# A change to a kernel

A Trainium2 kernel in raw Bass. Each change is traced through the code before it is run; then its result is given, and at the end why.

## The inputs

From the reference program:

~~~python
D_MODEL = 1024
BATCH = 1
SEQ = 512
DEPTH = 1
GDN_H = 4
GDN_DK = 128
GDN_DV = 128
GDN_W = GDN_H * GDN_DV
CONV_W = 4
CHUNK = 64
SB_H = 4
SB_D = 128
SB_W = SB_H * SB_D
Q_BLOCK = 128
MEM_H = 4
MEM_D = 128
MEM_W = MEM_H * MEM_D
N_MEM = 256
N_BRANCH = 3
D_FF = 4 * D_MODEL
EPS = 1e-6
IN_SIZES = (3 * GDN_W, GDN_W, GDN_H, GDN_H, 3 * SB_W, MEM_W, N_BRANCH * D_MODEL)
D_IN = sum(IN_SIZES)
kernel_name = "hybrid_gdn_stickbreak_memxattn_gated_merge"
_drawn_inputs = setup_inputs
def setup_inputs(seed: int = 0) -> dict:
    key = jax.random.key(seed)
    ks = jax.random.split(key, 24)
    f32 = jnp.float32
    nrm = lambda k, shape, scale: jax.random.normal(k, shape, f32) * scale
    gain = lambda k, n: 1.0 + 0.02 * jax.random.normal(k, (DEPTH, n), f32)
    dt = jnp.exp(jax.random.uniform(ks[5], (DEPTH, GDN_H), f32, np.log(1e-3), np.log(1e-1)))
    return {
        "x": nrm(ks[0], (BATCH, SEQ, D_MODEL), 1.0),
        "mem": nrm(ks[1], (BATCH, N_MEM, D_MODEL), 1.0),
        "norm1_g": gain(ks[2], D_MODEL),
        "w_in": nrm(ks[3], (DEPTH, D_MODEL, D_IN), D_MODEL ** -0.5),
        "conv_w": nrm(ks[4], (DEPTH, CONV_W, 3 * GDN_W), CONV_W ** -0.5),
        "a_log": jnp.log(jax.random.uniform(ks[6], (DEPTH, GDN_H), f32, 1.0, 16.0)),
        "dt_bias": jnp.log(jnp.expm1(dt)),
        "gdn_norm_g": gain(ks[7], GDN_DV),
        "sb_q_norm_g": gain(ks[8], SB_D),
        "sb_k_norm_g": gain(ks[9], SB_D),
        "mem_norm_g": gain(ks[10], D_MODEL),
        "w_mem_kv": nrm(ks[11], (DEPTH, D_MODEL, 2 * MEM_W), D_MODEL ** -0.5),
        "mem_q_norm_g": gain(ks[12], MEM_D),
        "mem_k_norm_g": gain(ks[13], MEM_D),
        "w_br_gdn": nrm(ks[14], (DEPTH, GDN_W, D_MODEL), GDN_W ** -0.5),
        "w_br_sb": nrm(ks[15], (DEPTH, SB_W, D_MODEL), SB_W ** -0.5),
        "w_br_mem": nrm(ks[16], (DEPTH, MEM_W, D_MODEL), MEM_W ** -0.5),
        "w_o": nrm(ks[17], (DEPTH, D_MODEL, D_MODEL), D_MODEL ** -0.5),
        "norm2_g": gain(ks[18], D_MODEL),
        "w_up": nrm(ks[19], (DEPTH, D_MODEL, D_FF), D_MODEL ** -0.5),
        "w_down": nrm(ks[20], (DEPTH, D_FF, D_MODEL), D_FF ** -0.5),
    }
def setup_inputs(seed=0):
    import zlib
    import numpy as np
    out = dict(_drawn_inputs(seed))
    spreads = {}
    factors = {'norm1_g': 4.036,
     'gdn_norm_g': 21.83,
     'sb_q_norm_g': 32.046,
     'sb_k_norm_g': 27.096,
     'mem_norm_g': 8.0,
     'mem_q_norm_g': 8.0,
     'mem_k_norm_g': 8.0,
     'norm2_g': 12.304}
    for name, (base, spread) in spreads.items():
        noise = np.random.default_rng([zlib.crc32(name.encode()), seed]).standard_normal(out[name].shape)
        drawn = base * np.exp(spread * noise) if base else spread * noise
        out[name] = __import__('jax').numpy.asarray(drawn.astype(out[name].dtype))
    for name, factor in factors.items():
        out[name] = (out[name] * factor).astype(out[name].dtype)
    return out
~~~

## The kernel

This version passes the check below. Parts that the changes do not touch are left out, as marked.

~~~python
import numpy as np
import concourse.bass as bass
from concourse import mybir
from contextlib import ExitStack
def hybrid_layer_kernel(nc, x, mem, norm1_g, w_in, conv_w, a_log, dt_bias, gdn_norm_g, sb_q_norm_g,
                        sb_k_norm_g, mem_norm_g, w_mem_kv, mem_q_norm_g, mem_k_norm_g, w_br_gdn,
                        w_br_sb, w_br_mem, w_o, norm2_g, w_up, w_down, out):
    F32, F32R, I32 = mybir.dt.float32, mybir.dt.float32r, mybir.dt.int32
    ALU, ACT, AX = mybir.AluOpType, mybir.ActivationFunctionType, mybir.AxisListType
    P = 128
    SEQ, D = x.shape[1], x.shape[2]
    N_MEM = mem.shape[1]
    H, DH, CHUNK = 4, 128, 64
    HW = H * DH
    EPS = 1e-6
    TT, KT = SEQ // P, D // P
    MT = N_MEM // P
    FF = w_up.shape[2]
    KU = 2
    KH = 4
    SLOTS = 4
    UW = 512
    QUARTERS = FF // D
    SCALE = float(DH) ** -0.5
    MASKED = -1e30
    CONV = conv_w.shape[1]
    C_GDN, C_Z = 0, 3 * HW
    C_AB = C_Z + HW
# ... lines 29 to 31 left out
    win = w_in[0].rearrange("(t p) n -> p t n", p=P)
    wkv = w_mem_kv[0].rearrange("(t p) n -> p t n", p=P)
    wbr = [w[0].rearrange("(t p) n -> p t n", p=P) for w in (w_br_sb, w_br_mem, w_br_gdn)]
    wo = w_o[0].rearrange("(t p) n -> p t n", p=P)
# ... lines 36 to 45 stand in the diff
    stage("sbv", 0, win, C_SB + 2 * HW, "AA", KT, TT, kt0=(0, KH))
    stage("memq", 0, win, C_MEMQ, "AA", KT, TT, kt0=(0, KH))
    stage("memk", 0, wkv, 0, "BB", KT, MT, kt0=(0, KH))
# ... lines 49 to 55 stand in the diff
    for br in range(3):
        for half in range(2):
            stage("gate", 2 * br + half, win, C_GATE + GATE_OF[br] * D + half * UW, "AA", KT, TT, kt0=(0, KH))
            stage("branch", 2 * br + half, wbr[br], half * UW, "B", H, TT, kt0=(BR_KT0[br],))
    for half in range(2):
# ... lines 61 to 70 stand in the diff
    LOOP_GROUPS = 4
    LOOP_UNITS = LOOP_GROUPS * GU
    LOOP_PIECES = LOOP_UNITS * TT
    TIMELINE = []
    placed = [0]
    def pieces_of(stage_name, i):
        return [n for n, p in enumerate(PIECES)
# ... lines 78 to 84 stand in the diff
    def dense_to(stage_name, i=0):
# ... lines 86 to 110 stand in the diff
        dense(5)
        step("sb_suffix", h)
        dense(4)
        step("sb_out", h)
        dense(2)
    dense_to("conv", 2)
    for part in (1, 0, 2):
# ... lines 118 to 127 stand in the diff
    for h in range(H):
        if h + 1 < H:
            step("mem_scores", h + 1)
        dense(2)
        step("mem_T", h)
        dense(2)
# ... lines 134 to 154 stand in the diff
            elif name == "gdn_oT":
                if t == 2:
                    assert placed[0] > max(pieces_of("branch", 1))
# ... lines 158 to 162 left out
    limit[0] = len(PIECES)
# ... lines 164 to 182 left out
    with ctx:
        def sb(name, shape, dt=F32):
            return ctx.enter_context(nc.sbuf_tensor(name, shape, dt))
        w_raw = sb("w_raw", [P, SLOTS, KU * UW])
        w_hi = sb("w_hi", [P, SLOTS, KU * UW], F32R)
# ... lines 188 to 192 left out
        slab_S = sb("slab_S", [P, 12, UW])
        slab_C = sb("slab_C", [P, 12, UW])
        slab_M = sb("slab_M", [P, 8, UW])
        slab_Z = sb("slab_Z", [P, TT, UW])
        work = sb("work", [P, 8, UW])
# ... lines 198 to 203 left out
        ident, neg_ones, tri_inc, tri_after, neg_tri, neg_big = (mats[:, i, :] for i in range(6))
        lvl = [mats[:, 6 + i, :] for i in range(6)]
        small = sb("small", [P, 440])
        used = [0]
# ... lines 208 to 220 stand in the diff
        beta = cols(TT * H).rearrange("p (t c) -> p t c", c=H)
        gcum = cols(TT * H).rearrange("p (t c) -> p t c", c=H)
        eg = cols(TT * H).rearrange("p (t c) -> p t c", c=H)
        e2 = cols(TT * H).rearrange("p (t c) -> p t c", c=H)
# ... lines 225 to 229 left out
        banks = [ctx.enter_context(nc.psum_tensor(f"sum{i}", [P, UW], F32)) for i in range(TT)]
        pa = [ctx.enter_context(nc.psum_tensor(f"mixer{i}", [P, UW], F32)) for i in range(4)]
        def heads_of(ap):
            return ap.rearrange("p (h d) -> p h d", h=H)
        def per_head(c):
            return c.unsqueeze(2).to_broadcast([P, H, DH])
# ... lines 236 to 244 stand in the diff
            sb_scored sb_abs sb_exp sb_ln sb_soft sb_summed sb_att sb_oT sb_hi sb_ready
            tanh_done silu_done qk_squared qk_summed qk_read factors_ready
# ... lines 247 to 253 left out
        S = {n: ctx.enter_context(nc.semaphore(n)) for n in names}
        raw_landed = [ctx.enter_context(nc.semaphore(f"raw_landed{i}")) for i in range(SLOTS)]
        bank_free = [ctx.enter_context(nc.semaphore(f"bank_free{i}")) for i in range(TT)]
        block = ctx.enter_context(nc.Block())
        def wait_emptied(eng, name, i, j):
            bank, use = EMPTIED[name, i, j]
            eng.wait_ge(bank_free[bank], use)
        def wait_mixed(eng, i, j):
            if i < 2:
                wait_emptied(eng, "branch", i, j)
            else:
# ... lines 265 to 270 stand in the diff
        def held(places, half, part, cols=slice(None)):
            buf, kt = places[half]
            return buf[:, part, kt:kt + KH, cols]
        HEADS = ([(sbq_T, t, g_sbq) for t in range(TT)] + [(sbk_T, t, g_sbk) for t in range(TT)] +
# ... lines 275 to 282 left out
        (g_kbg, g_decayed, g_lower, g_at, g_eg, g_state, g_Tt, g_T, g_X, g_C0, g_C1, g_wT, g_vnew, g_o,
         g_sq) = [heads_of(slab_M[:, i, :]) for i in range(8)] + [heads_of(work[:, i, :]) for i in range(7)]
        g_C = [g_C0, g_C1]
        def conv_tile(part, t):
# ... lines 287 to 293 stand in the diff
                sp.wait_ge(S["w_ready"], freed)
            sp.dma_start(w_raw[:, u % SLOTS, 0:kts * width].rearrange("p (t n) -> p t n", t=kts), src)\
              .then_inc(raw_landed[u % SLOTS], 16)
        @block.sync
        def _(sp):
# ... lines 299 to 311 stand in the diff
                    for t in range(TT):
                        sp.dma_start(norm_source(t), x[0, t * P:(t + 1) * P, :].rearrange("p (a n) -> p a n", a=2))\
                          .then_inc(S["x_again"], 16)
                load(sp, u, UNITS[u]["src"], u - SLOTS + 1)
            with sp.Fori(0, QUARTERS) as q:
                for n in range(LOOP_UNITS):
                    group, k = n // GU, KU * (n % GU)
                    if group < 2:
                        src = wup[:, k:k + KU, bass.ds(q * D + group * UW, UW)]
                    else:
                        src = wdown[:, bass.ds(q * KT + k, KU), (group - 2) * UW:(group - 1) * UW]
                    load(sp, NU + n, src, NU + n - SLOTS + 1 + q * LOOP_UNITS)
            for half in range(2):
                for t in range(TT):
                    sp.wait_ge(bank_free[t], BANK_USES[t] + (QUARTERS - 1) * LOOP_GROUPS + 3 + half)
                    sp.dma_start(out[0, t * P:(t + 1) * P, half * UW:(half + 1) * UW], slab_C[:, 2 * t + half, :])\
                      .then_inc(S["stored"], 16)
            sp.wait_ge(S["stored"], 16 * 2 * TT)
        @block.gpsimd
        def _(pool):
            sel = [0]
            def then(ins):
                sel[0] += 1
                ins.then_inc(S["masks_step"], 1)
                pool.wait_ge(S["masks_step"], sel[0])
            def blocks(dst, size, value):
                v = dst.rearrange("p (b s) -> p b s", s=size)
                then(pool.memset(dst, value))
                then(pool.affine_select(out=v, in_=v, compare_op=ALU.is_ge, fill=0.0, base=0,
                                        pattern=[[-size, P // size], [0, size]], channel_multiplier=1))
                then(pool.affine_select(out=v, in_=v, compare_op=ALU.is_ge, fill=0.0, base=size - 1,
                                        pattern=[[size, P // size], [0, size]], channel_multiplier=-1))
# ... lines 344 to 374 stand in the diff
        @block.tensor
        def _(pe):
# ... lines 377 to 381 left out
            def weights(slot, n, a, b):
                v = [w[:, slot, 0:n] for w in (w_hi, w_lo)]
                return [w[:, a:b] for w in v]
# ... lines 385 to 391 stand in the diff
                    pe.wait_ge(bank_free[p["bank"]], p["use"] - 1)
                if unit["stage"] == "sbq" and unit["first"]:
                    pe.wait_ge(S["act_ready"], 2 * (j + 1))
                if unit["stage"] == "memk" and p["opens_unit"]:
                    pe.wait_ge(S["act_ready"], 2 * (TT + MT))
                if unit["stage"] == "branch" and p["opens_unit"]:
                    pe.wait_ge(S[("sb_ready", "ms_ready", "g_ready")[unit["i"] // 2]], H)
# ... lines 399 to 407 stand in the diff
                        last = product(banks[p["bank"]][:, :], a, w, opens, closes)
                    else:
# ... lines 410 to 412 left out
            def four(dst, lhs, rhs, transpose=False):
                for h in range(H):
                    if transpose:
                        last = pe.transpose(dst[:, h, :], lhs[:, h, :], ident)
                    else:
                        last = pe.matmul(dst[:, h, :], lhs[:, h, :], rhs[:, h, :], start=True, stop=True)
                return last
            pe.wait_ge(S["ident_ready"], 1)
            for what, *i in TIMELINE:
                if what == "dense":
# ... lines 423 to 432 stand in the diff
                        for k in range(KH):
                            last = pe.transpose(pah[2 * (n % 2) + half][:, k, :], xn[:, half, k * P:(k + 1) * P], ident)
                        last.then_inc(S["norm_T_done"], 1)
                elif what == "heads_T":
                    m = i[0]
                    pe.wait_ge(S["head_scaled"], m + 1)
                    if m < 4:
# ... lines 440 to 446 stand in the diff
                    pe.wait_ge(S["masks_ready"], 1)
                    pe.wait_ge(S["head_ready"], 3 * TT + MT)
# ... lines 449 to 466 left out
                elif what == "sb_out":
                    h = i[0]
                    pe.wait_ge(S["sb_att"], 3 * (h + 1))
                    for j in range(TT):
                        wait_emptied(pe, "sbv", 0, j)
# ... lines 472 to 510 left out
                elif what == "mem_T":
# ... lines 512 to 518 left out
                    for m in range(MT):
                        for t in range(TT):
                            first = (t % 2) * N_MEM + m * P
# ... lines 522 to 531 left out
                elif what == "gdn_gram":
# ... lines 533 to 544 left out
                    four(pah[0], kT, kT).then_inc(S["g_grams"], 1)
# ... lines 546 to 550 left out
                elif what == "inv_T":
                    t = i[0]
                    pe.wait_ge(S["i_Tt"], 6 * t + 1)
                    four(pah[2], g_Tt, None, transpose=True).then_inc(S["i_T"], 1)
                elif what == "inv_X":
# ... lines 556 to 558 left out
                    four(pah[0], g_C[n % 2], g_T).then_inc(S["i_X"], 1)
                elif what == "inv_P":
                    t, n = i
                    pe.wait_ge(S["i_X_copied"], 5 * t + n + 1)
                    pe.wait_ge(S["i_Tt"], 6 * t + n + 1)
                    if n + 1 < len(LEVELS):
# ... lines 565 to 575 stand in the diff
                    pe.wait_ge(S["g_k_scaled"], t + 1)
                    four(pah[3], conv_tile(2, t), None, transpose=True).then_inc(S["g_vT_done"], 1)
                elif what == "gdn_uw":
                    t = i[0]
                    pe.wait_ge(S["i_Tt"], 6 * (t + 1))
                    pe.wait_ge(S["g_v_scaled"], t + 1)
                    four(pah[2], g_kbg, g_Tt).then_inc(S["g_uw"], 1)
# ... lines 583 to 604 left out
                elif what == "gdn_update":
# ... lines 606 to 613 left out
                        last = pe.matmul(pah[1][r, h, :], g_at[r, h, r], g_vnew[r, h, :], start=False, stop=True,
                                         skip_group_check=True)
# ... lines 616 to 622 stand in the diff
                    n = half * TT + t
                    wait_mixed(pe, 4 + half, t)
                    if n >= 4:
                        pe.wait_ge(S["mixT_ready"], n - 3)
                    else:
                        pe.wait_ge(S["g_ready"], TT)
# ... lines 629 to 642 left out
            with pe.Fori(0, QUARTERS) as q:
                for n in range(LOOP_UNITS):
# ... lines 645 to 648 left out
                    if group == 2:
                        pe.wait_ge(S["up_ready"], KU * (kp + 1) + q * KT)
                    for j in range(TT):
                        if kp == 0:
                            pe.wait_ge(bank_free[j], BANK_USES[j] + group + q * LOOP_GROUPS)
# ... lines 654 to 666 left out
        def _(act):
            at, order = [0], [0]
            def link(ins):
# ... lines 670 to 685 stand in the diff
                act.wait_ge(S["piece_done"], p["done"])
# ... lines 687 to 703 stand in the diff
                elif name == "ab":
                    act.activation(work[:, 6, :], src, ACT.Copy).then_inc(bank_free[bank], 1)
                elif name == "z":
                    act.activation(slab_Z[:, j, :], src, ACT.Tanh, scale=0.5).then_inc(S["z_tanh"], 1)
                elif name == "gate":
# ... lines 709 to 712 left out
                    act.activation(gate_t[:, j, :], src, ACT.Tanh, scale=0.5).then_inc(bank_free[bank], 1)
            def high_part(u, n, landed, freed):
                slot = u % SLOTS
                act.wait_ge(raw_landed[slot], landed)
                if freed is not None:
                    act.wait_ge(S["piece_done"], freed)
# ... lines 719 to 752 stand in the diff
                    dst, t, gain = HEADS[m]
                    if m == 0:
                        act.wait_ge(S["gain_scaled"], 1)
                    act.wait_ge(S["head_T_done"], m + 1)
                    act.activation(dst[:, :, t * P:(t + 1) * P], pah[m % 4], ACT.Copy, scale=gain)\
                       .then_inc(S["head_ready"], 1)
                elif what == "sb_scores":
# ... lines 760 to 765 left out
                    act.activation(sb_exps, sb_exps, ACT.Exp, scale=-1.0).then_inc(S["sb_exp"], 1)
# ... lines 767 to 788 left out
                elif what == "silu":
# ... lines 790 to 793 left out
                    act.activation(slab_S[:, n * H:(n + 1) * H, :], slab_C[:, part * H:(part + 1) * H, :], ACT.Tanh,
                                   scale=0.5).then_inc(S["tanh_done"], 1)
# ... lines 796 to 897 left out
            def quarter(q, units):
                ahead = SLOTS - 1
# ... lines 900 to 914 left out
        def _(dve):
            at, order = [0], [0]
            def link(ins):
                order[0] += 1
                ins.then_inc(S["dve_order"], 1)
                dve.wait_ge(S["dve_order"], order[0])
            def rsqrt(dst, src, mult, add, v=None, a=None, src_read=None):
                n = src.shape[1]
                if v is None:
                    v, a = nt_v[:, 0:n], nt_a[:, 0:n]
                link(dve.tensor_scalar(v, src, mult, add, ALU.mult, ALU.add))
                if src_read is not None:
                    dve.sem_inc(src_read, 1)
                link(dve.tensor_scalar(a.bitcast(I32), v.bitcast(I32), 1, None, ALU.logical_shift_right))
                link(dve.tensor_scalar(dst.bitcast(I32), a.bitcast(I32), -1.0, float(0x5F3759DF), ALU.mult, ALU.add))
                for _ in range(3):
                    link(dve.tensor_tensor(a, dst, dst, ALU.mult))
                    link(dve.scalar_tensor_tensor(out=a, in0=a, scalar=-0.5, in1=v, op0=ALU.mult, op1=ALU.mult))
                    link(dve.scalar_tensor_tensor(out=dst, in0=a, scalar=1.5, in1=dst, op0=ALU.add, op1=ALU.mult))
            def evacuate(p):
                unit, j, bank = UNITS[p["unit"]], p["j"], p["bank"]
                name, src = unit["stage"], banks[p["bank"]]
# ... lines 937 to 954 stand in the diff
                        ins = dve.scalar_tensor_tensor(out=y[:, tap:], in0=src[:, 0:SEQ - tap], scalar=w,
                                                       in1=y[:, tap:], op0=ALU.mult, op1=ALU.add)
                        if tap < CONV - 1:
                            link(ins)
                    ins.then_inc(bank_free[bank], 1)
                elif name == "z":
                    z = slab_Z[:, j, :]
                    dve.wait_ge(S["z_tanh"], j + 1)
                    dve.scalar_tensor_tensor(out=z, in0=z, scalar=1.0, in1=src[:, :], op0=ALU.add, op1=ALU.mult)\
                       .then_inc(bank_free[bank], 1)
                elif name == "branch":
                    mix = slab_S[:, 2 * j + unit["i"] % 2, :]
                    dve.wait_ge(S["piece_done"], p["done"])
                    wait_emptied(dve, "gate", unit["i"], j)
                    dst = mix if unit["i"] < 2 else gate_t[:, j, :]
                    ins = dve.scalar_tensor_tensor(out=dst, in0=gate_t[:, j, :], scalar=1.0, in1=src[:, :],
                                                   op0=ALU.add, op1=ALU.mult)
                    ins.then_inc(bank_free[bank], 1)
                    if unit["i"] >= 2:
                        dve.wait_ge(bank_free[bank], p["use"])
                        dve.tensor_tensor(mix, mix, gate_t[:, j, :], ALU.add).then_inc(S["mixed"], 1)
                elif name == "wo":
                    dve.wait_ge(S["piece_done"], p["done"])
                    dve.wait_ge(S["x_again"], 16 * TT)
# ... lines 979 to 987 stand in the diff
                        p = PIECES[at[0]]
                        at[0] += 1
# ... lines 990 to 1013 stand in the diff
                    h = i[0]
                    widths = ((0, SEQ), (1, SEQ - P), (2, SEQ - P))
# ... lines 1016 to 1022 left out
                elif what == "sb_out":
                    h = i[0]
                    dve.wait_ge(S["sb_hi"], h + 1)
                    dve.tensor_tensor(act_B[:, 1, h, :], pa[3][:, :], act_B[:, 0, h, :].bitcast(F32), ALU.subtract)\
# ... lines 1027 to 1032 stand in the diff
                    dve.wait_ge(S["ab_ln"], 1)
                    link(dve.scalar_tensor_tensor(out=glog, in0=tg, scalar=0.0, in1=gcum, op0=ALU.max, op1=ALU.add))
                    dve.scalar_tensor_tensor(out=glog, in0=glog, scalar=-1.0,
# ... lines 1036 to 1039 left out
                elif what == "decay_sums":
                    dve.wait_ge(S["decay_sums"], 1)
# ... lines 1042 to 1065 left out
                elif what == "mem_scores":
# ... lines 1067 to 1070 left out
                    top, total = mx[h % 2], rs[h % 2]
                    for n in range(TT // 2):
                        dve.reduce_max(total[:, 2 * n:2 * n + 2], pa[n][:, :].rearrange("p (t m) -> p t m", m=N_MEM),
                                       axis=AX.X).then_inc(S["ms_top"], 1)
# ... lines 1075 to 1086 left out
                elif what == "gdn_gram":
# ... lines 1088 to 1092 left out
                    for h in range(H):
                        ins = dve.tensor_scalar(g_decayed[:, h, :], pah[3][:, h, :], gcum[:, t, h:h + 1], 0.0,
# ... lines 1095 to 1097 left out
                    for h in range(H):
                        ins = dve.scalar_tensor_tensor(out=g_decayed[:, h, :], in0=g_decayed[:, h, :],
# ... lines 1100 to 1136 left out
                    dve.tensor_tensor(g_Tt, g_Tt, pah[1], ALU.subtract).then_inc(S["i_Tt"], 1)
# ... lines 1138 to 1154 left out
                    dve.tensor_tensor(z, g_o, z, ALU.mult).then_inc(S["g_o_scaled"], 1)
# ... lines 1156 to 1210 left out
def kernel(**inputs):
# ... lines 1212 to 1215 left out
    for name in _INS:
        a = np.ascontiguousarray(inputs[name])
        arrays[f"in_{name}"] = a
        args.append(nc.dram_tensor(f"in_{name}", a.shape, mybir.dt.from_np(a.dtype), kind="ExternalInput").ap())
    shape = arrays["in_x"].shape
    args.append(nc.dram_tensor("layer_out", shape, mybir.dt.float32, kind="ExternalOutput").ap())
    hybrid_layer_kernel(nc, *args)
    return run_bass_kernel_spmd(nc, [arrays], core_ids=[0]).results[0]["layer_out"]
~~~

## The check

Each version is built for the chip and then run in the instruction-level simulator with its race detector on. The run must end, and the outputs must be finite and agree with the reference within bounds. A version can fail by a data race, a semaphore race, a deadlock, NaN or inf, wrong values, a read of memory that it has not written, or a refusal by the build. The simulator fills memory that was never written with NaN and refuses most reads of bytes that still belong to an earlier tile. The race detector takes semaphore waits and drains, with what follows from them, as order. Queue order serves between TensorE's matmuls and transposes, except in the row-tile case below; on another engine it does not order a compute instruction's write after an earlier compute instruction's read, whatever the distance. It also counts as data races, when nothing orders them, two engines on one PSUM bank and 32-partition quadrant, reads included; two matmuls from different row tiles of one tiling mode into one bank and quadrant; and two Pool instructions in which different Q7 cores both read or both write the same 16 partitions, the cores being counted from each operand's start partition. A wait on an engine's compute instruction covers its earlier compute instructions. Most reads of SBUF or PSUM bytes last written under another tensor's name are refused, padding included.

## Change 1, to the kernel above

~~~diff
--- before.py
+++ after.py
@@ -36,10 +36,10 @@
     wup = w_up[0].rearrange("(t p) n -> p t n", p=P)
     wdown = w_down[0].rearrange("(t p) n -> p t n", p=P)
     UNITS = []
-    def stage(name, i, w, col, act, kts, tiles, kind="tok", bank0=0, kt0=(0, 0), width=UW):
-        for n, k in enumerate(range(0, kts, KU)):
-            UNITS.append(dict(stage=name, i=i, src=w[:, k:k + KU, col:col + width], act=act[k // KH], kt0=kt0[k // KH] + k % KH,
-                              first=n == 0, last=k + KU == kts, kind=kind,
+    def stage(name, i, w, col, act, kts, tiles, kind="tok", bank0=0, kt0=(0, 0), width=UW, ku=KU):
+        for n, k in enumerate(range(0, kts, ku)):
+            UNITS.append(dict(stage=name, i=i, src=w[:, k:k + ku, col:col + width], act=act[k // KH], kt0=kt0[k // KH] + k % KH,
+                              first=n == 0, last=k + ku == kts, kind=kind,
                               outs=[(bank0 + j, j) for j in range(tiles)]))
     stage("sbq", 0, win, C_SB, "AA", KT, TT, kt0=(0, KH))
     stage("sbk", 0, win, C_SB + HW, "AA", KT, TT, kt0=(0, KH))
@@ -49,7 +49,7 @@
     stage("memv", 0, wkv, HW, "BB", KT, MT, bank0=MT, kt0=(0, KH))
     for part in range(3):
         stage("conv", part, win, C_GDN + part * HW, "AA", KT, H, kind="chan", kt0=(0, KH))
-    stage("ab", 0, win, C_AB, "AA", KT, 1, kind="chan", kt0=(0, KH), width=P)
+    stage("ab", 0, win, C_AB, "AA", KT, 1, kind="chan", kt0=(0, KH), width=P, ku=KT)
     stage("z", 0, win, C_Z, "AA", KT, TT, kt0=(0, KH))
     GATE_OF = (1, 2, 0)
     BR_KT0 = (0, H, 0)
@@ -61,10 +61,15 @@
         stage("wo", half, wo, half * UW, "BA", KT, TT, kt0=(KH, 0))
     NU = len(UNITS)
     PIECES, BANK_USES = [], [0] * TT
-    for u, unit in enumerate(UNITS):
-        for n, (bank, j) in enumerate(unit["outs"]):
-            BANK_USES[bank] += unit["first"]
-            PIECES.append(dict(unit=u, bank=bank, j=j, opens_unit=n == 0, use=BANK_USES[bank], done=len(PIECES) + 1))
+    order = [(u, n) for n in range(TT) for u in range(2)]
+    order += [(u, n) for u in range(2, NU) for n in range(len(UNITS[u]["outs"]))]
+    for u, n in order:
+        unit = UNITS[u]
+        bank, j = unit["outs"][n]
+        BANK_USES[bank] += unit["first"]
+        ahead = {0: [-1, 0], 1: [], 2: [1, 2]}.get(u, [u]) if n == 0 else []
+        PIECES.append(dict(unit=u, bank=bank, j=j, opens_unit=n == 0, use=BANK_USES[bank], done=len(PIECES) + 1,
+                           ahead=ahead))
         unit["done"] = len(PIECES)
     EMPTIED = {(UNITS[p["unit"]]["stage"], UNITS[p["unit"]]["i"], p["j"]): (p["bank"], p["use"]) for p in PIECES}
     GU = KT // KU
@@ -78,7 +83,7 @@
                 if (UNITS[p["unit"]]["stage"], UNITS[p["unit"]]["i"]) == (stage_name, i)]
     limit = [min(pieces_of("branch", 4))]
     def dense(n):
-        n = min(n, limit[0] - placed[0])
+        n = max(0, min(n, limit[0] - placed[0]))
         placed[0] += n
         if n:
             TIMELINE.append(("dense", n))
@@ -86,25 +91,32 @@
         dense(max(pieces_of(stage_name, i)) + 1 - placed[0])
     def step(name, *i):
         TIMELINE.append((name, *i))
-    for i in range(TT):
-        step("norm", i)
-        if i:
-            step("norm_T", i - 1)
-    step("norm_T", TT - 1)
+    step("params")
+    step("norm", 0, 1)
+    step("norm_T", 0)
+    step("norm", 1, 2)
+    step("norm_T", 1)
+    dense(2)
+    step("norm", 2, 4)
+    step("norm_T", 2)
+    dense(2)
+    step("norm_T", 3)
+    dense(2 * TT)
+    step("norm", TT, TT + MT)
+    dense(3)
+    for i in range(TT, TT + MT):
+        step("norm_T", i)
+        dense(2)
     heads = 0
-    dense(TT * 2 + 2)
-    for i in range(TT, TT + MT):
-        step("norm", i)
-        dense(1)
-        step("norm_T", i)
-        dense(1)
-    for name, tiles in (("sbq", TT), ("sbk", TT), ("sbv", 0), ("memq", TT), ("memk", MT)):
+    dense_to("sbq")
+    for name, tiles, then in (("sbq", TT, "sbk"), ("sbk", TT, "sbv"), ("memq", TT, "memk"), ("memk", MT, "memv")):
         dense_to(name)
+        dense(4 if name == "memk" else 6)
         for _ in range(tiles):
-            if name == "sbq" or name == "sbk" or name == "memq":
-                dense(2)
             step("heads_T", heads)
+            dense(1 if then.startswith("mem") else 2)
             heads += 1
+        dense_to(then)
     dense_to("memv")
     for h in range(H):
         step("sb_scores", h)
@@ -118,10 +130,10 @@
         step("silu", part)
     dense_to("ab")
     step("decay_logits")
+    dense(3)
+    step("decay_sums")
     dense(2)
     step("qk_squares")
-    dense(1)
-    step("decay_sums")
     step("mem_scores", 0)
     dense(2)
     step("qk_norms")
@@ -134,21 +146,23 @@
         step("mem_out", h)
         dense(1)
     LEVELS = [2, 4, 8, 16, 32]
-    tile_steps = [(0, "gdn_gram"), (3, "gdn_out"), (4, "gdn_oT"), (4, "inv_T")]
-    for lv in range(len(LEVELS)):
-        tile_steps.append((2, "inv_X", lv))
+    tile_steps = [(1, "gdn_gram"), (1, "gdn_out"), (5, "inv_T"), (1, "inv_X", 0), (1, "gdn_oT"), (2, "inv_P", 0)]
+    for lv in range(1, len(LEVELS)):
+        tile_steps.append((1, "inv_X", lv))
         if lv == 1:
             tile_steps.append((0, "gdn_kT"))
         if lv == 2:
             tile_steps.append((0, "gdn_vT"))
-        tile_steps.append((2, "inv_P", lv))
-    tile_steps += [(3, "gdn_uw"), (2, "gdn_read", 0), (2, "gdn_update", 0), (2, "gdn_read", 1), (2, "gdn_update", 1)]
+        tile_steps.append((1, "inv_P", lv))
+    tile_steps += [(1, "gdn_uw"), (1.5, "gdn_read", 0), (1, "gdn_update", 0), (1.5, "gdn_read", 1),
+                   (1, "gdn_update", 1)]
+    after = [(1, "gdn_gram"), (0, "gdn_out"), (5, "gdn_oT")]
     start, paced = placed[0], 0
-    total = sum(TT * s[0] for s in tile_steps) + sum(s[0] for s in tile_steps[:3])
+    total = sum(TT * s[0] for s in tile_steps) + sum(s[0] for s in after)
     for t in range(TT + 1):
-        for weight, name, *i in tile_steps if t < TT else tile_steps[:3]:
+        for weight, name, *i in tile_steps if t < TT else after:
             paced += weight
-            dense(start + (limit[0] - start) * paced // total - placed[0])
+            dense(start + int((limit[0] - start) * paced / total + 1e-6) - placed[0])
             if name == "gdn_out":
                 if t:
                     step("gdn_out", t - 1)
@@ -208,13 +222,15 @@
         def cols(n):
             used[0] += n
             return small[:, used[0] - n:used[0]]
-        g1, g2, gm = cols(KT), cols(KT), cols(KT)
+        g1, gm, g2 = cols(KT), cols(KT), cols(KT)
         g_gdn, g_sbq, g_sbk, g_mq, g_mk = cols(1), cols(1), cols(1), cols(1), cols(1)
         conv_c = cols(CONV * 3 * H).rearrange("p (w c) -> p w c", w=CONV)
+        NPAR = used[0]
+        params = small[:, 0:NPAR]
         alog, dtb = cols(H), cols(H)
-        ssx, rsx, mlp_scale = cols(TT + MT + TT), cols(2), cols(TT)
-        nt_v, nt_a = cols(8), cols(8)
-        ssh, rsh = cols(2 * H), cols(2 * H)
+        ssx, rsx, mlp_scale = cols(TT + MT + TT), cols(TT + MT), cols(TT)
+        nt_v, nt_a = cols(TT * H), cols(TT * H)
+        ssh, rsh = cols(TT * H), cols(TT * H)
         ab = cols(TT * 2 * H).rearrange("p (t c) -> p t c", c=2 * H)
         tg = cols(TT * H).rearrange("p (t c) -> p t c", c=H)
         glog = cols(TT * H).rearrange("p (t c) -> p t c", c=H)
@@ -236,9 +252,9 @@
         def all_heads(m):
             return m.unsqueeze(1).to_broadcast([P, H, P])
         names = """w_high w_ready piece_done
-            par_small par_conv masks_step ident_ready masks_ready x_landed0 x_landed1 x_landed2 x_landed3 m_landed0 m_landed1
+            par_rows par_T_done par_decay params_ready masks_step ident_ready masks_ready x_landed0 x_landed1 x_landed2 x_landed3 m_landed0 m_landed1
             x_again stored
-            norm_ss norm_scaled norm_T_done norm_gained norm_hi act_ready
+            norm_ss norm_factor norm_scaled norm_T_done norm_gained norm_hi act_ready
             gain_scaled head_scaled head_T_done head_ready
             conv_tap ab_T_done ab_tok ab_exp ab_ln glog_ready
             decay_sums decay_exps decay_tok
@@ -265,6 +281,8 @@
                 eng.wait_ge(S["mixed"], TT * (i - 2) + j + 1)
         def norm_source(i):
             return slab_C[:, 2 * i:2 * i + 2, :]
+        def norm_gained(i, half):
+            return heads_of(work[:, 4 + 2 * (i % 2) + half, :])
         def norm_dest(i, half, part):
             buf, t = (act_A, i) if i < TT else (act_B, i - TT)
             return buf[:, part, KH * half:KH * half + KH, t * P:(t + 1) * P]
@@ -287,7 +305,7 @@
             return slab_C[:, part * H:(part + 1) * H, t * P:(t + 1) * P]
         pah = [heads_of(p[:, :]) for p in pa]
         def o_bank(t):
-            return pah[1] if t < TT - 1 else pah[3]
+            return pah[3]
         def load(sp, u, src, freed):
             kts, width = src.shape[1], src.shape[2]
             if freed is not None:
@@ -299,13 +317,15 @@
             for i in range(TT):
                 sp.dma_start(norm_source(i), x[0, i * P:(i + 1) * P, :].rearrange("p (a n) -> p a n", a=2))\
                   .then_inc(S[f"x_landed{i}"], 16)
-                if i < 2:
-                    load(sp, i, UNITS[i]["src"], None)
-            for u in range(2, SLOTS):
-                load(sp, u, UNITS[u]["src"], None)
+                if i:
+                    load(sp, i - 1, UNITS[i - 1]["src"], None)
+            load(sp, TT - 1, UNITS[TT - 1]["src"], None)
             for i in range(MT):
                 sp.dma_start(norm_source(TT + i), mem[0, i * P:(i + 1) * P, :].rearrange("p (a n) -> p a n", a=2))\
                   .then_inc(S[f"m_landed{i}"], 16)
+            with nc.allow_non_contiguous_dma(reason="small parameters"):
+                for dst, src in ((alog, a_log), (dtb, dt_bias)):
+                    sp.dma_start(dst, src[0].partition_broadcast(P)).then_inc(S["par_decay"], 16)
             for u in range(SLOTS, NU):
                 if UNITS[u]["stage"] == "branch" and UNITS[u]["first"] and UNITS[u]["i"] == 5:
                     sp.wait_ge(S["g_upd"], 2 * TT)
@@ -344,31 +364,40 @@
             def triangle(dst, base, step_p, step_f, fill=0.0):
                 then(pool.affine_select(out=dst, in_=dst, compare_op=ALU.is_ge, fill=fill, base=base,
                                         pattern=[[step_f, P]], channel_multiplier=step_p))
-            blocks(ident, 1, 1.0)
+            then(pool.memset(ident, 1.0))
+            triangle(ident, 0, 1, -1)
+            triangle(ident, 0, -1, 1)
             pool.sem_inc(S["ident_ready"], 1)
-            then(pool.memset(neg_ones, -1.0))
-            then(pool.memset(neg_tri, -1.0))
-            triangle(neg_tri, 0, 1, -1)
-            then(pool.memset(neg_big, 0.0))
-            triangle(neg_big, -1, -1, 1, fill=MASKED)
-            blocks(tri_inc, CHUNK, 1.0)
-            triangle(tri_inc, 0, -1, 1)
-            blocks(tri_after, CHUNK, 1.0)
-            triangle(tri_after, -1, 1, -1)
-            for n in range(6):
-                blocks(lvl[n], 2 << n, 1.0)
-            for n in range(5, 0, -1):
-                then(pool.tensor_tensor(lvl[n], lvl[n], lvl[n - 1], ALU.subtract))
-            for n in range(6):
-                triangle(lvl[n], -1, -1, 1)
-            pool.sem_inc(S["masks_ready"], 1)
+            def masks(n):
+                if n == 0:
+                    then(pool.memset(neg_ones, -1.0))
+                    then(pool.memset(neg_tri, -1.0))
+                    triangle(neg_tri, 0, 1, -1)
+                    then(pool.memset(neg_big, 0.0))
+                    triangle(neg_big, -1, -1, 1, fill=MASKED)
+                elif n == 1:
+                    blocks(tri_inc, CHUNK, 1.0)
+                    triangle(tri_inc, 0, -1, 1)
+                    blocks(tri_after, CHUNK, 1.0)
+                    triangle(tri_after, -1, 1, -1)
+                elif n < 8:
+                    blocks(lvl[n - 2], 2 << (n - 2), 1.0)
+                elif n == 8:
+                    for m in range(5, 0, -1):
+                        then(pool.tensor_tensor(lvl[m], lvl[m], lvl[m - 1], ALU.subtract))
+                elif n == 9:
+                    for m in range(6):
+                        triangle(lvl[m], -1, -1, 1)
+                    pool.sem_inc(S["masks_ready"], 1)
             def low_part(u, n, count):
                 slot = u % SLOTS
                 pool.wait_ge(S["w_high"], count)
                 pool.tensor_tensor(w_lo[:, slot, 0:n], w_raw[:, slot, 0:n], w_hi[:, slot, 0:n].bitcast(F32),
                                    ALU.subtract).then_inc(S["w_ready"], 1)
             for u, unit in enumerate(UNITS):
-                low_part(u, KU * unit["src"].shape[2], u + 1)
+                low_part(u, unit["src"].shape[1] * unit["src"].shape[2], u + 1)
+                if u >= SLOTS - 1:
+                    masks(u - SLOTS + 1)
             with pool.Fori(0, QUARTERS) as q:
                 for n in range(LOOP_UNITS):
                     low_part(NU + n, KU * UW, NU + n + 1 + q * LOOP_UNITS)
@@ -385,7 +414,7 @@
             def piece(p):
                 unit = UNITS[p["unit"]]
                 slot, j, act = p["unit"] % SLOTS, p["j"], ACTS[unit["act"]]
-                width = unit["src"].shape[2]
+                kts, width = unit["src"].shape[1], unit["src"].shape[2]
                 if p["opens_unit"]:
                     pe.wait_ge(S["w_ready"], p["unit"] + 1)
                 if unit["first"] and p["use"] > 1:
@@ -399,9 +428,9 @@
                 if unit["stage"] == "wo":
                     half = (unit["act"], unit["kt0"] // KH) != ("B", 1)
                     pe.wait_ge(S["mixT_ready"], half * TT + j + 1)
-                for k in range(KU):
-                    w = weights(slot, KU * width, k * width, (k + 1) * width)
-                    opens, closes = unit["first"] and k == 0, unit["last"] and k == KU - 1
+                for k in range(kts):
+                    w = weights(slot, kts * width, k * width, (k + 1) * width)
+                    opens, closes = unit["first"] and k == 0, unit["last"] and k == kts - 1
                     kt = unit["kt0"] + k
                     if unit["kind"] == "tok":
                         a = [act[:, part, kt, j * P:(j + 1) * P] for part in range(2)]
@@ -423,10 +452,16 @@
                     for _ in range(i[0]):
                         piece(PIECES[at[0]])
                         at[0] += 1
+                elif what == "params":
+                    pe.wait_ge(S["par_rows"], 16 * 9)
+                    pe.transpose(pa[3][:, 0:NPAR], work[0:NPAR, 3, 0:P], ident[0:NPAR, 0:NPAR])\
+                      .then_inc(S["par_T_done"], 1)
                 elif what == "norm_T":
                     n = i[0]
                     pe.wait_ge(S["norm_scaled"], n + 1)
-                    xn = work[:, 2 * (n % 2):2 * (n % 2) + 2, :]
+                    if n == 1:
+                        pe.wait_ge(S["params_ready"], 1)
+                    xn = norm_source(n)
                     for half in range(2):
                         if n >= 2:
                             pe.wait_ge(S["norm_gained"], 2 * (n - 2) + half + 1)
@@ -440,7 +475,7 @@
                         pe.wait_ge(S["norm_gained"], 2 * (TT + MT))
                     else:
                         pe.wait_ge(S["head_ready"], m - 3)
-                    four(pah[m % 4], heads_of(work[:, 6 + m % 2, :]), None, transpose=True)\
+                    four(pah[m % 4], heads_of(work[:, m % 4, :]), None, transpose=True)\
                         .then_inc(S["head_T_done"], 1)
                 elif what == "sb_scores":
                     h = i[0]
@@ -565,11 +600,11 @@
                         four(pah[2], g_Tt, g_X).then_inc(S["i_Pt"], 1)
                     if t and n == 0:
                         pe.wait_ge(S["g_o_scaled"], t)
-                        if t > 1:
-                            pe.wait_ge(S["g_ready"], t - 1)
                     four(pah[1], g_X, g_Tt).then_inc(S["i_P"], 1)
                 elif what == "gdn_kT":
                     t = i[0]
+                    if t > 1:
+                        pe.wait_ge(S["g_ready"], t - 1)
                     four(pah[3], conv_tile(1, t), None, transpose=True).then_inc(S["g_kT_done"], 1)
                 elif what == "gdn_vT":
                     t = i[0]
@@ -616,7 +651,11 @@
                     last.then_inc(S["g_o_sum"], 1)
                 elif what == "gdn_oT":
                     t = i[0]
-                    pe.wait_ge(S["g_o_scaled"], min(t + 2, TT))
+                    pe.wait_ge(S["g_o_scaled"], t + 1)
+                    if t < TT - 2:
+                        pe.wait_ge(S["i_Tt"], 6 * (t + 2) + 1)
+                    elif t == TT - 1:
+                        pe.wait_ge(S["g_ready"], TT - 1)
                     four(o_bank(t), heads_of(slab_Z[:, t, :]), None, transpose=True).then_inc(S["g_oT"], 1)
                 elif what == "mix_T":
                     half, t = i
@@ -670,16 +709,13 @@
                 order[0] += 1
                 ins.then_inc(S["act_order"], 1)
                 act.wait_ge(S["act_order"], order[0])
-            with nc.allow_non_contiguous_dma(reason="small parameters"):
-                for dst, src in ((g1, norm1_g), (gm, mem_norm_g), (g2, norm2_g)):
-                    act.dma_start(dst, src[0].rearrange("(t p) -> p t", p=P)).then_inc(S["par_small"], 16)
-                for dst, src in ((g_gdn, gdn_norm_g), (g_sbq, sb_q_norm_g), (g_sbk, sb_k_norm_g),
-                                 (g_mq, mem_q_norm_g), (g_mk, mem_k_norm_g)):
-                    act.dma_start(dst, src[0].rearrange("(p a) -> p a", a=1)).then_inc(S["par_small"], 16)
-                for dst, src in ((alog, a_log), (dtb, dt_bias)):
-                    act.dma_start(dst, src[0].partition_broadcast(P)).then_inc(S["par_small"], 16)
-                for w in range(CONV):
-                    act.dma_start(conv_c[:, w, :], conv_w[0, w].rearrange("(c p) -> p c", p=P)).then_inc(S["par_conv"], 16)
+            row = 0
+            for src in (norm1_g, mem_norm_g, norm2_g, gdn_norm_g, sb_q_norm_g, sb_k_norm_g, mem_q_norm_g,
+                        mem_k_norm_g, conv_w):
+                src = src[0].rearrange("w (c p) -> (w c) p", p=P) if src is conv_w else\
+                    src[0].rearrange("(t p) -> t p", p=P)
+                act.dma_start(work[row:row + src.shape[0], 3, 0:P], src).then_inc(S["par_rows"], 16)
+                row += src.shape[0]
             def evacuate(p):
                 unit, j, bank = UNITS[p["unit"]], p["j"], p["bank"]
                 name = unit["stage"]
@@ -687,17 +723,17 @@
                 src = banks[bank][:, :]
                 if name in HEAD_STAGE:
                     m = HEAD_STAGE[name] + j
-                    if m >= 2:
-                        act.wait_ge(S["head_scaled"], m - 1)
-                    act.activation(slab_Z[:, m % 2, :], src, ACT.Copy)
-                    act.activation(slab_Z[:, 2 + m % 2, :], src, ACT.Square).then_inc(bank_free[bank], 1)
+                    if m >= 4:
+                        act.wait_ge(S["head_T_done"], m - 3)
+                    else:
+                        act.wait_ge(S["params_ready"], 1)
+                    act.activation(work[:, m % 4, :], src, ACT.Copy)
+                    act.activation(slab_Z[:, m % 4, :], src, ACT.Square).then_inc(bank_free[bank], 1)
                 elif name == "sbv":
                     act.activation(sb_v[:, j, :], src, ACT.Copy).then_inc(bank_free[bank], 1)
                 elif name == "memv":
                     act.activation(mem_v[:, j, :], src, ACT.Copy).then_inc(bank_free[bank], 1)
                 elif name == "conv":
-                    if unit["i"] == 0 and j == 0:
-                        act.wait_ge(S["par_conv"], 16 * CONV)
                     act.activation(slab_C[:, unit["i"] * H + j, :], src, ACT.Copy,
                                    scale=conv_c[:, CONV - 1, unit["i"] * H + j:unit["i"] * H + j + 1])\
                        .then_inc(S["conv_tap"], 1)
@@ -719,34 +755,33 @@
                 act.activation(w_hi[:, slot, 0:n], w_raw[:, slot, 0:n], ACT.Copy).then_inc(S["w_high"], 1)
             def high_part_ahead(u):
                 u += SLOTS - 1
-                n = KU * UNITS[u]["src"].shape[2] if u < NU else KU * UW
+                n = UNITS[u]["src"].shape[1] * UNITS[u]["src"].shape[2] if u < NU else KU * UW
                 high_part(u, n, 16 * (u // SLOTS + 1), UNITS[u - SLOTS]["done"] if u >= SLOTS else None)
             for what, *i in TIMELINE:
                 if what == "dense":
                     for _ in range(i[0]):
                         p = PIECES[at[0]]
                         at[0] += 1
-                        if p["opens_unit"]:
-                            high_part_ahead(p["unit"])
+                        for u in p["ahead"]:
+                            high_part_ahead(u)
                         if UNITS[p["unit"]]["last"]:
                             evacuate(p)
                 elif what == "norm":
-                    n = i[0]
-                    if n < TT:
-                        act.wait_ge(S[f"x_landed{n}"], 16)
-                    else:
-                        act.wait_ge(S[f"m_landed{n - TT}"], 16)
-                    if n >= 2:
-                        act.wait_ge(S["norm_T_done"], 2 * (n - 1))
-                    act.activation(work[:, 2 * (n % 2):2 * (n % 2) + 2, :], norm_source(n), ACT.Square,
-                                   accum_out=ssx[:, n:n + 1]).then_inc(S["norm_ss"], 1)
-                    if n < SLOTS - 1:
-                        high_part_ahead(n - SLOTS + 1)
+                    for n in range(*i):
+                        act.wait_ge(S[f"x_landed{n}" if n < TT else f"m_landed{n - TT}"], 16)
+                        act.activation(slab_S[:, 2 * n:2 * n + 2, :], norm_source(n), ACT.Square,
+                                       accum_out=ssx[:, n:n + 1]).then_inc(S["norm_ss"], 1)
+                    if i[0] < 2:
+                        high_part_ahead(i[0] - SLOTS + 1)
+                    for n in range(*i):
+                        act.wait_ge(S["norm_factor"], n + 1)
+                        act.activation(norm_source(n), norm_source(n), ACT.Copy, scale=rsx[:, n:n + 1])\
+                           .then_inc(S["norm_scaled"], 1)
                 elif what == "norm_T":
                     n = i[0]
                     for half in range(2):
                         act.wait_ge(S["norm_gained"], 2 * n + half + 1)
-                        act.activation(norm_dest(n, half, 0), heads_of(work[:, 4 + half, :]), ACT.Copy)\
+                        act.activation(norm_dest(n, half, 0), norm_gained(n, half), ACT.Copy)\
                            .then_inc(S["norm_hi"], 1)
                 elif what == "heads_T":
                     m = i[0]
@@ -937,18 +972,17 @@
                 if name in HEAD_STAGE:
                     m = HEAD_STAGE[name] + j
                     wait_emptied(dve, name, 0, j)
-                    ss, r = ssh[:, 0:H], rsh[:, 0:H]
-                    link(dve.reduce_sum(ss, heads_of(slab_Z[:, 2 + m % 2, :]), axis=AX.X))
-                    rsqrt(r, ss, 1.0 / DH, EPS)
-                    if m >= 2:
-                        dve.wait_ge(S["head_T_done"], m - 1)
-                    dve.tensor_tensor(heads_of(work[:, 6 + m % 2, :]), heads_of(slab_Z[:, m % 2, :]), per_head(r),
-                                      ALU.mult).then_inc(S["head_scaled"], 1)
+                    ins = dve.reduce_sum(ssh[:, j * H:(j + 1) * H], heads_of(slab_Z[:, m % 4, :]), axis=AX.X)
+                    if (j + 1) * P == (SEQ if name != "memk" else N_MEM):
+                        link(ins)
+                        rsqrt(rsh[:, 0:(j + 1) * H], ssh[:, 0:(j + 1) * H], 1.0 / DH, EPS)
+                        for n in range(j + 1):
+                            copy = heads_of(work[:, (m - j + n) % 4, :])
+                            dve.tensor_tensor(copy, copy, per_head(rsh[:, n * H:(n + 1) * H]), ALU.mult)\
+                               .then_inc(S["head_scaled"], 1)
                 elif name == "conv":
                     c = unit["i"] * H + j
                     y = slab_C[:, c, :]
-                    if c == 0:
-                        dve.wait_ge(S["par_conv"], 16 * CONV)
                     dve.wait_ge(S["conv_tap"], c + 1)
                     for tap in range(1, CONV):
                         w = conv_c[:, CONV - 1 - tap, c:c + 1]
@@ -979,9 +1013,6 @@
                     x1 = slab_C[:, 2 * j + unit["i"], :]
                     dve.scalar_tensor_tensor(out=x1, in0=src[:, :], scalar=0.5, in1=x1, op0=ALU.mult, op1=ALU.add)\
                        .then_inc(bank_free[bank], 1)
-            dve.wait_ge(S["par_small"], 160)
-            link(dve.tensor_scalar(g_sbq, g_sbq, SCALE, None, ALU.mult))
-            dve.tensor_scalar(g_mq, g_mq, SCALE, None, ALU.mult).then_inc(S["gain_scaled"], 1)
             for what, *i in TIMELINE:
                 if what == "dense":
                     for _ in range(i[0]):
@@ -990,24 +1021,28 @@
                         if UNITS[p["unit"]]["last"]:
                             evacuate(p)
                 elif what == "norm":
-                    n = i[0]
-                    dve.wait_ge(S["norm_ss"], n + 1)
-                    r = rsx[:, n % 2:n % 2 + 1]
-                    rsqrt(r, ssx[:, n:n + 1], 1.0 / D, EPS)
-                    dve.tensor_scalar(work[:, 2 * (n % 2):2 * (n % 2) + 2, :], norm_source(n), r, None, ALU.mult)\
-                       .then_inc(S["norm_scaled"], 1)
+                    dve.wait_ge(S["norm_ss"], i[1])
+                    rsqrt(rsx[:, i[0]:i[1]], ssx[:, i[0]:i[1]], 1.0 / D, EPS)
+                    dve.sem_inc(S["norm_factor"], i[1] - i[0])
                 elif what == "norm_T":
                     n = i[0]
+                    if n == 0:
+                        dve.wait_ge(S["par_T_done"], 1)
+                        dve.tensor_copy(params, pa[3][:, 0:NPAR]).then_inc(S["params_ready"], 1)
+                        dve.wait_ge(S["params_ready"], 1)
+                        dve.tensor_scalar(g_sbq, g_sbq, SCALE, None, ALU.mult)
+                        dve.tensor_scalar(g_mq, g_mq, SCALE, None, ALU.mult).then_inc(S["gain_scaled"], 1)
                     gain = g1 if n < TT else gm
                     for half in range(2):
                         dve.wait_ge(S["norm_T_done"], 2 * n + half + 1)
-                        if n:
-                            dve.wait_ge(S["act_ready"], 2 * n + half - 1)
-                        dve.tensor_tensor(heads_of(work[:, 4 + half, :]), pah[2 * (n % 2) + half],
+                        if n > 1:
+                            dve.wait_ge(S["act_ready"], 2 * (n - 2) + half + 1)
+                        dve.tensor_tensor(norm_gained(n, half), pah[2 * (n % 2) + half],
                                           gain[:, KH * half:KH * half + KH].unsqueeze(2).to_broadcast([P, KH, P]),
                                           ALU.mult).then_inc(S["norm_gained"], 1)
+                    for half in range(2):
                         dve.wait_ge(S["norm_hi"], 2 * n + half + 1)
-                        dve.tensor_tensor(norm_dest(n, half, 1), heads_of(work[:, 4 + half, :]),
+                        dve.tensor_tensor(norm_dest(n, half, 1), norm_gained(n, half),
                                           norm_dest(n, half, 0).bitcast(F32), ALU.subtract)\
                            .then_inc(S["act_ready"], 1)
                 elif what == "sb_scores":
@@ -1027,6 +1062,7 @@
                        .then_inc(S["sb_ready"], 1)
                 elif what == "decay_logits":
                     dve.wait_ge(S["ab_T_done"], 1)
+                    dve.wait_ge(S["par_decay"], 32)
                     link(dve.tensor_copy(ab, pa[0][:, :].rearrange("p (t c) -> p t c", c=P)[:, :, 0:2 * H]))
                     dve.tensor_tensor(tg, ab[:, :, 0:H], dtb.unsqueeze(1).to_broadcast([P, TT, H]), ALU.add)\
                        .then_inc(S["ab_tok"], 1)
~~~

### Trace

1. The hunks, in the diff's order.
 - `stage` gains `ku`; "ab" becomes one unit of eight K-tiles.
 - PIECES interleaves units 0 and 1 and gains `ahead`.
 - `dense` is clamped, and the opening, head and decay TIMELINE steps are reordered.
 - The GDN weights are changed.
 - `small` is laid out again, with `params` of NPAR columns and wider rsx, ssh and nt.
 - Semaphores par_rows, par_T_done, par_decay, params_ready and norm_factor are added.
 - `norm_gained` uses work 4-7 and `o_bank` is always pah[3].
 - SP load order changes and a_log/dt_bias move to SP.
 - Pool masks are spread over units 3 to 12.
 - PE gets the params transpose, new norm_T and head sources, and new oT/kT waits.
 - ACT loads parameter rows and scales norms in place.
 - DVE batches the head factors.

2. Parameter order. The rows are norm1 0-7, mem_norm 8-15, norm2 16-23, five gains 24-28 and conv_w "(w c)" 29-76, so NPAR = 24+5+48 = 77. The columns are `g1, gm, g2`, five gains in the same order, then conv_c as (w c). They match. The transpose takes work[0:77,3,0:128] to pa[3][:,0:77] after `par_rows` 16*9 = 144 from nine DMAs. The identity is p-f>=0 followed by f-p>=0, a diagonal. PE norm_T(1), which writes pah[3], waits `params_ready`. ACT's first write to work[3] is m=3, which waits it too.

3. Is a gain read too early? DVE waits on `params_ready` before g_sbq, g_mq and g1. ACT waits it in evacuations m<4, before conv_c, and waits gain_scaled at heads_T(0). For alog/dtb, `par_decay` 32 precedes DVE's tg. ACT's own use of alog is in left-out lines.

4. The small-column count up to e2 is 77+8+10+6+4+32+32+32+16+16+64 = 297 of 440, a growth of 36. The few lines after it are left out.

5. Opening pieces. The order is (0,0),(1,0),(0,1),(1,1),...; unit 0 done = 7, unit 1 done = 8, and each bank's use is 1. ACT high parts are unit 0 at norm(0,1), unit 1 at norm(1,2), 2 and 3 at piece (0,0), and 4 and 5 at (2,0), waiting piece_done 7 and 8, both earlier in PE order. Pool sees 0,1,2,3,... in order. SP issues x0,x1,w0,x2,w1,x3,w2,w3. Piece j waits act_ready 2(j+1). For j=0 this follows norm_T(0); for j=2 it stands after norm_T(3). No cycle appears.

6. In-place norm. ACT Square reads slab_C[2n:2n+2], then a Copy writes it. Is the write after read ordered? ACT waits `norm_factor` n+1; DVE raises it only after `norm_ss` i[1] and the linked rsqrt. For norm(2,4) both squares count 4 first. Square output slab_S reaches index 11 of 12. The factors occupy separate rsx columns. PE reads after norm_scaled n+1.

7. norm_gained(n,half) is reused at n-2. DVE waits act_ready 2(n-2)+half+1, the subtract that itself followed norm_hi. n=2, half 0 waits 1; n=5, half 1 waits 8. PE's banks are gated by norm_gained 2(n-2)+half+1. This closes.

8. Heads. ACT m>=4 waits head_T_done m-3. That transpose waited head_scaled, which follows the reduce of slab_Z[m%4], so both buffers are free. Batches fire at j=3, or j=1 for memk; work indices are 0..3 and 12%4=0,1. rsh is rewritten only after `link(ins)` on a later reduce, which covers the earlier multiplies. Placement: sbk's last pieces are 28-31 and heads_T(0..3) sit at 22, 24, 26, 28, so m=4 waits 1 after heads_T(2). memk: m=12 is piece 70 after heads_T(8) and waits 9; m=13 is piece 71 after heads_T(9) and waits 10. There is no deadlock. sb_scores on PE waits all fourteen head_ready.

9. The ab unit. 8*128 = 1024 = KU*UW fills the slot. kt runs 0..7 in act A, opening at k=0 and closing at k=7. NU falls to 85, no longer a multiple of 4. Does slot rotation survive? SP, Pool and high_part use u % SLOTS with u = NU+n, and LOOP_UNITS = 16 keeps it periodic. `high_part_ahead` counts u//SLOTS+1 loads. PE's loop slot expression is left out.

10. Masks. n=2..7 builds lvl 0..5, n=8 subtracts, and n=9 triangles and raises masks_ready at u=12. The PE wait stands after unit 23's pieces, which do not depend on it in reverse. Later Pool low parts only run later, so no cycle forms.

11. Pacing. The weights sum to 11+8+6 = 25 per tile, total 100+6 = 106. At t=2, oT has paced = 59. branch 4 starts at piece 257 and branch 1 ends at 192. With start at least 136, placed reaches about 203, so the assert holds. The clamp keeps counts non-negative, and the `int` keeps them whole.

12. oT in pah[3]. The kT wait `g_ready` t-1 and the old wait imply oT(t) is placed in tile t+2. oT(0) waits i_Tt 13, oT(1) waits 19: the gram's g_decayed reads of pah[3] precede those. kT(2) then waits g_ready 1, kT(3) waits 2, so the evacuation is covered. inv_P's pah[1] waits g_o_scaled t, which still covers DVE's reading of pah[1]. oT(3) waits g_ready 3.

13. Does oT(2) lack a wait on tile 3's last pah[3] reader? It now waits only g_o_scaled 3. The vT(3) reader closes through uw's `g_v_scaled` 4. Whether gdn_read or gdn_update uses pah[3] is in left-out lines; nothing printed shows an unread use.

14. decay_sums now precedes qk_squares. Their banks and waits are left out; the DVE and ACT bodies follow the same TIMELINE, so program order stays consistent across engines.

15. The printed lines close every new access. The riskiest is oT(2) into pah[3], closed as far as printed by `g_v_scaled` at gdn_uw; the decay_sums move and the PE loop slots come next. The forecast is a pass with doubt left for a race in those places.

Verdict before the run: it passes the check (chance of passing: 70 in 100).

### Result

The version passed the check.

## Why change 1 passed

A near version read memory that it had not written, or went out of bounds:

~~~text
RuntimeError: Attempt to read data for sbuf tensor w_hi (id: 7) accessed memory that's uninitialized
~~~

From that version to this one:

~~~diff
--- before.py
+++ after.py
@@ -68,5 +68,5 @@
         bank, j = unit["outs"][n]
         BANK_USES[bank] += unit["first"]
-        ahead = [u] * (n == 0) if u > 2 or u == 0 else [1, 2] * (u == 2 and n == 0)
+        ahead = {0: [-1, 0], 1: [], 2: [1, 2]}.get(u, [u]) if n == 0 else []
         PIECES.append(dict(unit=u, bank=bank, j=j, opens_unit=n == 0, use=BANK_USES[bank], done=len(PIECES) + 1,
                            ahead=ahead))
@@ -772,5 +772,5 @@
                         act.activation(slab_S[:, 2 * n:2 * n + 2, :], norm_source(n), ACT.Square,
                                        accum_out=ssx[:, n:n + 1]).then_inc(S["norm_ss"], 1)
-                    if i[0] < SLOTS - 1:
+                    if i[0] < 2:
                         high_part_ahead(i[0] - SLOTS + 1)
                     for n in range(*i):
~~~

The easiest place to break is the pairing of ACT's high parts with Pool's low parts. Pool's `low_part(u, ...)` waits only on a count, `pool.wait_ge(S["w_high"], count)` with count u + 1, and then reads `w_hi` in slot u % 4. ACT must therefore convert units in numerical order. That rule comes from the code.

`high_part_ahead` adds `SLOTS - 1` = 3. Here `norm(0,1)` converts unit 0 and `norm(1,2)` unit 1. The first `dense(2)` opens unit 0, whose `[-1, 0]` converts units 2 and 3. Opening unit 2 with `[1, 2]` converts 4 and 5. The order is unbroken.

In the near version `if i[0] < SLOTS - 1` left unit 2 to `step("norm", 2, 4)`, which stands after that `dense(2)`, while `ahead` for unit 0 was `[0]`, unit 3. Unit 3 was converted third and raised `w_high` to 3. Pool's low part of unit 2 could then read slot 2 of `w_hi`, which nothing had written. The message names `w_hi` as uninitialized. It does not name the pair, so Pool as the reader is likely. The two differing lines together move unit 2 ahead of unit 3.

On a chip. No chip run of this version is shown, and a pass in the simulator leaves that open.

The trace in hindsight. The forecast was right. Step 5 decided it: units 0, 1, then "2 and 3 at piece (0,0)", with Pool taking them in order.

Step 8 is false: "heads_T(0..3) sit at 22, 24, 26, 28" and "m=4 waits 1 after heads_T(2)". By `dense_to("sbq")` 19 pieces are placed, so `dense(6)` reaches 25 and the transposes sit at 25, 27, 29, 31. Piece 28, m=4, follows heads_T(1). Its wait of 1 is still met, and the memk figures hold.

Steps 3, 4, 9, 12, 13 and 14 rested partly on left-out lines. The pass settles, for the simulator, the doubts on the loop slots, the last reader of pah[3] and the moved `decay_sums`.

To carry over. When pieces or steps are reordered around a producer that signals by a bare count, list the order in which it handles the units and compare it with the order in which the consumer indexes its slots.
